# A change to a kernel

A Trainium2 kernel in raw Bass. Each change is traced through the code before it is run; then its result is given, and at the end why.

## The inputs

From the reference program:

~~~python
D_MODEL = 2048
BATCH = 1
SEQ = 256
DEPTH = 2
F32 = jnp.float32
ALPHA = (2.0 * DEPTH) ** 0.25
BETA = (8.0 * DEPTH) ** -0.25
RWKV_HEAD_DIM = 64
RWKV_DIM = D_MODEL // 2
RWKV_HEADS = RWKV_DIM // RWKV_HEAD_DIM
DECAY_LORA = 96
ICL_LORA = 96
GATE_LORA = 256
W_DECAY_SCALE = 0.606531
RWKV_GN_EPS = 64e-5
RWKV_SHIFT_COLS = 3 * RWKV_DIM + DECAY_LORA + ICL_LORA + GATE_LORA
GLA_HEADS = 4
GLA_VDIM = D_MODEL // 2
GLA_KDIM = GLA_VDIM // 2
GLA_DK = GLA_KDIM // GLA_HEADS
GLA_DV = GLA_VDIM // GLA_HEADS
GLA_GATE_LORA = 16
GLA_GATE_NORMALIZER = 16.0
GLA_CHUNK = 64
AB_IN = RWKV_SHIFT_COLS + 2 * GLA_KDIM + GLA_VDIM + GLA_GATE_LORA + GLA_VDIM
AB_OUT = RWKV_DIM + GLA_VDIM
DIFF_HEAD_DIM = 64
DIFF_V_DIM = 2 * DIFF_HEAD_DIM
DIFF_HEADS = D_MODEL // DIFF_V_DIM
DIFF_Q_DIM = DIFF_HEADS * 2 * DIFF_HEAD_DIM
DIFF_VDIM_TOT = DIFF_HEADS * DIFF_V_DIM
Q_BLOCK = 128
ROPE_THETA = 10000.0
D_FF = -(-(8 * D_MODEL) // (3 * 256)) * 256
N_EVEN = (DEPTH + 1) // 2
~~~

The reference program's inputs, by name, type and shape:

~~~text
x: float32 [1, 256, 2048]
c: float32 [1, 2048]
ada_w: float32 [2, 2, 2048, 6144]
ada_b: float32 [2, 2, 6144]
ln_g: float32 [2, 2, 2048]
ln_b: float32 [2, 2, 2048]
ffn_w_in: float32 [2, 2048, 11264]
ffn_w_out: float32 [2, 5632, 2048]
ab_w_in: float32 [1, 2048, 6608]
ab_w_out: float32 [1, 2048, 2048]
rwkv_mu: float32 [1, 3520]
rwkv_w0: float32 [1, 2, 1024]
rwkv_w_up: float32 [1, 2, 96, 1024]
rwkv_a0: float32 [1, 1024]
rwkv_a_up: float32 [1, 96, 1024]
rwkv_g_up: float32 [1, 256, 1024]
rwkv_k_k: float32 [1, 1024]
rwkv_k_a: float32 [1, 1024]
rwkv_r_k: float32 [1, 16, 64]
rwkv_gn_g: float32 [1, 1024]
rwkv_gn_b: float32 [1, 1024]
gla_gate_up: float32 [1, 2, 16, 512]
gla_gate_b: float32 [1, 2, 512]
gla_norm_g: float32 [1, 256]
diff_w_in: float32 [1, 2048, 6144]
diff_w_out: float32 [1, 2048, 2048]
diff_lambda: float32 [1, 4, 64]
diff_subln_g: float32 [1, 128]
~~~

## The kernel

This version passes the check below. Parts that the changes do not touch are left out, as marked.

~~~python
from contextlib import ExitStack
import numpy as np
import concourse.bass as bass
from concourse import mybir
ALU = mybir.AluOpType
ACT = mybir.ActivationFunctionType
F32 = mybir.dt.float32
F32R = mybir.dt.float32r
AX_X = mybir.AxisListType.X
P = 128
D = 2048
SEQ = 256
NT = SEQ // P
KT = D // P
W = 512
# ... lines 16 to 19 left out
RW = D // 2
PAIRS = RW // P
LORA = 96
GATE = 256
Z_WD = 3 * RW
# ... lines 25 to 27 left out
GH = 4
DK = 128
DV = 256
Z_K = Z_Q + GH * DK
Z_V = Z_K + GH * DK
Z_GG = Z_V + GH * DV
GLORA = 16
Z_OG = Z_GG + GLORA
Z = Z_OG + GH * DV
ABC = -(-Z // W)
CH = 64
NCH = SEQ // CH
NU = 2 * NCH
LEVELS = 6
# ... lines 42 to 45 left out
EPS = 1e-5
# ... lines 47 to 49 left out
T_GB, T_NG, T_SUB, T_C = 220, 228, 230, 231
T_ADA = 247
T_N = T_ADA + 192
TABS = (0, 128, 247, 343, 439)
C_ID, C_ONES, C_HEADS, C_SCORE, C_GLA, C_LEVEL, C_RESET, C_COS, C_SIN = (
# ... lines 55 to 66 left out
    same = p[:, None] // CH == p[None, :] // CH
# ... lines 68 to 86 left out
def build_trunk(nc, x_in, c_in, ada_w, ada_b, ln_g, ln_b, ffn_w_in, ffn_w_out, ab_w_in, ab_w_out,
# ... lines 88 to 90 left out
    with ExitStack() as ctx:
        def sb(name, shape, dt=F32, stack=ctx):
            return stack.enter_context(nc.sbuf_tensor("s_" + name, shape, dt))
        def sem(name):
            return ctx.enter_context(nc.semaphore(name))
        cst = sb("cst", [P, C_N])
        tab = sb("tab", [P, T_N])
# ... lines 98 to 102 left out
        small = sb("small", [P, 96])
# ... lines 104 to 109 left out
        xf = xt[:].rearrange("p a d -> p (a d)").rearrange("p (k t) -> p k t", t=SEQ)
# ... lines 111 to 126 left out
        r2 = ExitStack()
# ... lines 128 to 133 left out
        r2 = ExitStack()
        rows = sb("rows", [P, 4, P], stack=r2)
        r2.close()
        r2 = ExitStack()
# ... lines 138 to 169 left out
        R_dec = sb("R_dec", [P, 3, NCH, 2], stack=r2)
        r2.close()
# ... lines 172 to 189 stand in the diff
        A_pT = adawf[:, 2048:2560].rearrange("p (k t) -> p k t", t=SEQ)
        A_qkT = adawf[:, 2560:3584].rearrange("p (b j t) -> p b j t", b=2, t=SEQ)
        A_sq = adawf[:, 3584:3840].rearrange("p (i n) -> p i n", n=P)
# ... lines 193 to 201 stand in the diff
        R_up = rawf[:, 6 * NU * P:6 * NU * P + 5 * P].rearrange("p (a n) -> p a n", n=P)
        R_lora = rawf[:, 6 * NU * P + 5 * P:6 * NU * P + 5 * P + 4 * SEQ].rearrange("p (j t) -> p j t", t=SEQ)
        R_AB = [xf[:, 8 + 4 * b:12 + 4 * b].rearrange("p k (u s n) -> p (k u) s n", s=2, n=CH) for b in range(2)]
# ... lines 205 to 208 left out
        pa = ctx.enter_context(nc.psum_tensor("pa", [P, 2, W], F32))
        pb = ctx.enter_context(nc.psum_tensor("pb", [P, 2, W], F32))
        py = ctx.enter_context(nc.psum_tensor("py", [P, 2, W], F32))
        pt = ctx.enter_context(nc.psum_tensor("pt", [P, 2, W], F32))
# ... lines 213 to 221 stand in the diff
        level_masks = cst[:, C_LEVEL:C_LEVEL + 2 * LEVELS * CH].rearrange("p (d l n) -> p d l n", d=2, l=LEVELS)
        eye2 = cst[:, C_I2:C_I2 + CH]
        def level_mask(lv):
            return level_masks[:, :, lv].unsqueeze(2).to_broadcast((P, 2, NCH, CH))
# ... lines 226 to 269 left out
        v_turned = sem("v_turned")
        uv_ready = sem("uv_ready")
# ... lines 272 to 283 left out
        g_ready = sem("g_ready")
        ab_turned = sem("ab_turned")
        abt_ready = sem("abt_ready")
        q_done = sem("q_done")
        qc_ready = sem("qc_ready")
        first_ready = sem("first_ready")
        bonus_out = sem("bonus_out")
        vc_ready = sem("vc_ready")
        v_done = sem("v_done")
        w_done = sem("w_done")
        wc_ready = sem("wc_ready")
        tail_done = sem("tail_done")
# ... lines 296 to 300 left out
        gg_ready = sem("gg_ready")
        og_ready = sem("og_ready")
        gla_in = sem("gla_in")
        head_done = sem("head_done")
        g_logit = sem("g_logit")
        g_turned = sem("g_turned")
        g_qk = sem("g_qk")
# ... lines 308 to 310 left out
        g_logs = sem("g_logs")
        g_exps = sem("g_exps")
        g_prod = sem("g_prod")
# ... lines 314 to 316 left out
        g_attm = sem("g_attm")
        g_kv = sem("g_kv")
        g_states = sem("g_states")
        g_o = sem("g_o")
        g_sq = sem("g_sq")
        g_var = sem("g_var")
        g_rstd = sem("g_rstd")
        g_on = sem("g_on")
        g_oT = sem("g_oT")
        split_hi = sem("split_hi")
        split_lo = sem("split_lo")
# ... lines 328 to 370 left out
        s_ready = sem("s_ready")
        y_done = sem("y_done")
        y_ready = sem("y_ready")
# ... lines 374 to 384 left out
        def high(act, c, s, width=W):
            act.wait_ge(raw_in[s], c * 16 + (16 * FIRST_JOBS + 16))
            act.wait_ge(unit_done, c * 4 + s + 1)
            act.activation(wh[:, s % 2, :, 0:width], raw[:, s, :, 0:width], ACT.Copy).then_inc(hi_done, 1)
        def low(dve, c, s, width=W):
            dve.wait_ge(hi_done, c * 4 + s + 1)
            dve.tensor_tensor(wl[:, s % 2, :, 0:width], raw[:, s, :, 0:width],
                              wh[:, s % 2, :, 0:width].bitcast(F32), ALU.subtract).then_inc(lo_done, 1)
# ... lines 393 to 426 left out
        def part_cols(pe, g, bank=None):
# ... lines 428 to 435 left out
        def part_store(dve, g, bank=None):
# ... lines 437 to 449 left out
        def cond_store(dve, j, bank=None):
# ... lines 451 to 454 left out
        def multiply(pe, c, s, lhs, bank, width=W, start=True, stop=True, tile0=None, k0=None,
                     free=None):
# ... lines 457 to 472 left out
        def project(pe, c, n, lhs, done, free, bank, width=W, call=None, between=None, ready=None):
# ... lines 474 to 535 left out
        def gate_pe(pe, n, g, bank, late=False):
# ... lines 537 to 610 left out
        def out_sp(sp, c0, wv, first=0):
# ... lines 612 to 614 left out
        def out_act(act, c0, n0, n, ahead=0):
            end_load(act, n)
            for q in range(4):
                for s in range(4):
                    if q or s >= ahead:
                        high(act, c0 + q, s)
                    if q and s == 0:
# ... lines 622 to 624 left out
                        act.activation(ysum[:, 1, (q - 1) * W:q * W], pa[:, 1], ACT.Copy).then_inc(pa_free, 1)
# ... lines 626 to 628 left out
            act.wait_ge(pa_done, n0 + 4)
            act.activation(ysum[:, 0, 3 * W:], pa[:, 0], ACT.Copy).then_inc(pa_free, 1)
            act.wait_ge(unit_done, (c0 + 4) * 4 + 2)
            act.activation(ysum[:, 1, 3 * W:], pa[:, 1], ACT.Copy).then_inc(pa_free, 1)
        def out_dve(dve, c0, n0, n, ahead=0):
            for q in range(4):
                for s in range(4):
                    if q or s >= ahead:
                        low(dve, c0 + q, s)
                    if q and s == 2:
                        if n == 0:
                            dve.wait_ge(x_in_sem, 32)
                        dve.wait_ge(pa_free, 2 + 2 * (n0 + q))
# ... lines 642 to 652 stand in the diff
                x = qkv[:, i, at:at + D // 2].rearrange("p (n c f) -> p n c f", c=2, f=32)
                x1, x2 = x[:, :, 0], x[:, :, 1]
                t1, t2 = A_tmp[:, 0], A_tmp[:, 1]
                def wave(at):
# ... lines 657 to 923 left out
        def _(pool):
# ... lines 925 to 932 left out
            for c in range(PAIRS):
# ... lines 934 to 936 left out
                pool.tensor_tensor(small[:, 24:28], small[:, 16:20], half_neg.to_broadcast((P, NCH)),
# ... lines 938 to 943 stand in the diff
            for h in range(GH):
# ... lines 945 to 973 left out
        def _(act):
# ... lines 975 to 1066 left out
            def turned_ab(t, part):
                act.wait_ge(ab_turned, 2 * t + part + 1)
                bank = (P2, P3)[part]
                act.activation(R_AT[:, t % 2, part * NCH:(part + 1) * NCH].rearrange("p u s n -> p (u s n)"), bank,
                               ACT.Copy).then_inc(abt_ready, 1)
            def turned_v(t):
                act.wait_ge(v_turned, t + 1)
                act.activation(R_VV[:, t % 2].rearrange("p c n -> p (c n)"), P1[:, 0:SEQ], ACT.Copy).then_inc(uv_ready, 1)
            def level_v(t, lv):
                act.wait_ge(v_done, 5 * t + lv + 1)
                act.activation(flat(R_V), L2, ACT.Copy).then_inc(vc_ready, 1)
            def level_w(t, lv):
                act.wait_ge(w_done, 5 * t + lv)
                act.activation(flat(R_WF if lv == LEVELS - 1 else R_W), L3, ACT.Copy).then_inc(wc_ready, 1)
            def chain_x(c, i):
                act.wait_ge(x_done, 4 * c + i + 1)
                act.activation(flat(R_X), C1[:, 0:2 * CH], ACT.Copy).then_inc(xs_ready, 1)
            def chain_u(c, i):
                act.wait_ge(u_done, 4 * c + i + 1)
                act.activation(R_U[:, i:NU - i:NU - 1 - 2 * i], C1[:, 2 * CH:4 * CH].rearrange("p (d n) -> p d n", n=CH),
                               ACT.Copy, scale=-1.0).then_inc(u_ready, 1)
            def output(c):
                act.wait_ge(y_done, c + 1)
                if c:
                    act.wait_ge(ybd_ready, c)
# ... lines 1092 to 1098 stand in the diff
                act.activation(b, b, ACT.Exp, scale=-1.0)
            def gla_ln(pair):
                b = L_b[:, 2 * pair:2 * pair + 2]
                act.activation(b, b, ACT.Ln, bias=1.0).then_inc(g_soft, 1)
            def gla_qk(h):
# ... lines 1104 to 1158 stand in the diff
                    chain_x(c, 1)
                if lev:
# ... lines 1161 to 1207 stand in the diff
                    level_v(n, 0)
# ... lines 1209 to 1235 stand in the diff
            high(act, C_FFN0, 0)
            high(act, C_FFN0, 1)
# ... lines 1238 to 1247 left out
            def turned_qk(h):
# ... lines 1249 to 1251 left out
                act.activation(A_qkT[:, h % 2].rearrange("p j t -> p (j t)"), pt[:, 0], ACT.Copy).then_inc(at_T, 1)
            def exps(h):
# ... lines 1254 to 1256 left out
                for c in range(2):
                    for i in range(NT):
                        m = 2 * c + i
                        act.activation(A_p[:, h % 2, c, i], at_scores_bank(h, c)[:, i * SEQ:(i + 1) * SEQ], ACT.Exp,
                                       scale=0.125, bias=A_s[:, h % 4, 4 + m:5 + m],
                                       accum_out=A_s[:, h % 4, 8 + m:9 + m])
# ... lines 1263 to 1268 left out
            def squares(h):
                act.wait_ge(at_o, h + 1)
                for i in range(NT):
                    act.activation(A_sq[:, i], at_out_bank(h)[:, i * P:(i + 1) * P], ACT.Square,
                                   scale=A_s[:, h % 4, 12 + i:13 + i], accum_out=A_s[:, h % 4, 20 + i:21 + i])
                act.drain().then_inc(at_sq, 1)
            def split_high(m):
                act.wait_ge(at_scaled, 2 * m + 2)
                act.activation(hth[:, 2 * m:2 * m + 2], A_t2[:, m % 2], ACT.Copy).then_inc(at_hi, 1)
# ... lines 1278 to 1298 left out
        def _(dve):
# ... lines 1300 to 1421 left out
            def level_q(t, lv):
                dve.wait_ge(q_done, 5 * t + lv)
                dve.tensor_tensor(R_Q[:].rearrange("p (d c) n -> p d c n", d=2), by_chunk(L1), level_mask(lv),
                                  ALU.mult).then_inc(qc_ready, 1)
            def state(c, i):
# ... lines 1427 to 1437 left out
            def moments(c):
# ... lines 1439 to 1445 left out
                dve.tensor_scalar(small[:, 16:20], R_mv[:, :, 1], GN_EPS, None, ALU.add).then_inc(ys_var, 1)
            def normed(c):
                dve.wait_ge(ys_rstd, c + 1)
                for k in range(NCH):
                    ins = dve.tensor_scalar(R_yn[:, k], R_y[:, k], R_mv[:, k, 0:1], small[:, 24 + k:25 + k],
                                            ALU.subtract, ALU.mult)
                ins.then_inc(ybd_ready, 1)
            def finish(c):
                dve.wait_ge(yt_done, c + 1)
                dve.scalar_tensor_tensor(R_bonus[:, c % 3], P3[:, SEQ:W], tab[:, T_GNG + c:T_GNG + c + 1], R_bonus[:, c % 3],
                                         ALU.mult, ALU.add)
                dve.drain()
                dve.scalar_tensor_tensor(xf[:, c], R_bonus[:, c % 3], tab[:, T_GNB + c:T_GNB + c + 1], R_g[:, c % 4],
                                         ALU.add, ALU.mult).then_inc(tail_done, 1)
# ... lines 1460 to 1466 stand in the diff
                ins = dve.scalar_tensor_tensor(L_b[:, h], L_x[:, h], -1.0, L_x[:, h], ALU.mult, ALU.max)
                dve.drain()
                if h % 2:
                    ins.then_inc(g_x, 1)
                    x = L_x[:, h - 1:h + 1]
                    dve.tensor_scalar(x, x, 0.0, 1.0 / 16, ALU.min, ALU.mult)
            def logs(pair):
# ... lines 1474 to 1478 left out
                for h in range(2):
                    dve.tensor_tensor_scan(b[:, h, 0], reset, x[:, h, 0], 0.0, ALU.mult, ALU.add)
                    ins = dve.tensor_tensor_scan(b[:, h, 1][:, ::-1], reset, x[:, h, 1][:, ::-1], 0.0, ALU.mult, ALU.add)
                ins.then_inc(g_logs, 1)
            def prods(h):
# ... lines 1484 to 1497 stand in the diff
                    mask = cst[:, C_GLA + d * P:C_GLA + (d + 1) * P].unsqueeze(1).to_broadcast((P, NT, P))
                    ins = dve.scalar_tensor_tensor(L_att[:, h % 2, d],
                                                   G_att[:, d * SEQ:(d + 1) * SEQ].rearrange("p (i n) -> p i n", n=P), 3e38,
                                                   mask, ALU.min, ALU.mult)
                ins.then_inc(g_attm, 1)
            def states(h):
                dve.wait_ge(g_kv, h + 1)
                if h:
                    dve.wait_ge(g_o, h)
                for i in range(NCH - 1):
                    for d in range(2):
                        c = i if d == 0 else NCH - 1 - i
                        end = c * CH + (CH - 1 if d == 0 else 0)
# ... lines 1511 to 1517 left out
                dve.drain().then_inc(g_states, 1)
            def gated(h):
                dve.wait_ge(g_rstd, h + 1)
                if h == 0:
# ... lines 1522 to 1536 stand in the diff
                                  hth[:, 2 * g:2 * g + 2].bitcast(F32), ALU.subtract).then_inc(split_lo, 1)
# ... lines 1538 to 1581 stand in the diff
                    unit_keys(n)
                    factors(n)
                if lev:
                    level_q(t, 5)
                if front:
                    masked(n, 0)
                    masked(n, 1)
                    first(n)
                if lev:
                    cond_step(dve, 32 + 2 * t)
# ... lines 1592 to 1624 stand in the diff
            ffn_dve(dve, C_FFN0, 0, 0, 1, 48)
            end_dve(dve, 1, C_DIFF)
# ... lines 1627 to 1654 left out
            def split_low(m):
                dve.wait_ge(at_hi, m + 1)
                dve.tensor_tensor(htl[:, 2 * m:2 * m + 2], A_t2[:, m % 2], hth[:, 2 * m:2 * m + 2].bitcast(F32),
                                  ALU.subtract).then_inc(at_done, 1)
# ... lines 1659 to 1665 left out
            def normed(h):
                dve.wait_ge(at_rstd, h + 1)
                for i in range(NT):
                    ins = dve.tensor_scalar(A_on[:, h // 2 % 2, i, h % 2 * P:h % 2 * P + P],
                                            at_out_bank(h)[:, i * P:(i + 1) * P], A_s[:, h % 4, 18 + i:19 + i], None, ALU.mult)
                ins.then_inc(at_on, 1)
# ... lines 1672 to 1708 left out
        def _(pe):
# ... lines 1710 to 1818 left out
            def turn_v(t):
                pe.wait_ge(g_ready, 4 * t + 4)
                for k in range(NCH):
                    mm = two(unit(P1, k), R_v[:, t % 2, k * CH:(k + 1) * CH], eye2, start=(k == 0))
                mm.then_inc(v_turned, 1)
# ... lines 1824 to 1834 left out
            def level_q(t, lv):
                pe.wait_ge(vc_ready, 5 * t + lv)
                for u in range(NU):
                    mm = two(unit(L1, u), R_GA[:, t % 3, u, 0:CH], R_V[:, u], start=(u == 0))
                mm.then_inc(q_done, 1)
            def level_v(t, lv):
                pe.wait_ge(qc_ready, 5 * t + lv)
                if lv > 1:
                    pe.wait_ge(wc_ready, 5 * t + lv - 1)
                for u in range(NU):
                    mm = two(unit(L2, u), R_W[:, u], R_Q[:, u])
                mm.then_inc(v_done, 1)
            def level_w(t, lv):
                pe.wait_ge(qc_ready, 5 * t + lv)
                if lv > 1:
                    pe.wait_ge(wc_ready, 5 * t + lv - 1)
                for u in range(NU):
                    mm = two(unit(L3, u), R_Q[:, u], R_W[:, u])
                mm.then_inc(w_done, 1)
# ... lines 1854 to 1868 left out
            def chain_u(c, i):
                if i == 0:
                    pe.wait_ge(wc_ready, 5 * c + 5)
                pe.wait_ge(xs_ready, 4 * c + i + 1)
                for d, k, u in chunks(i):
                    mm = two(unit(C1, 2 + d), R_WF[:, u], R_X[:, d], start=(d == 0))
                mm.then_inc(u_done, 1)
            def chain_s(c, i):
# ... lines 1877 to 1884 left out
            def outputs(c):
# ... lines 1886 to 1893 left out
                mm.then_inc(y_done, 1)
            def bonus(n):
                pe.wait_ge(q_ready, n + 1)
                if n > 1:
# ... lines 1898 to 1980 stand in the diff
                    for i in range(NT):
# ... lines 1982 to 2015 stand in the diff
                if chain:
# ... lines 2017 to 2083 stand in the diff
            turn_pe(pe, 1)
            ffn_pe(pe, C_FFN0, 0, 0, 1, 48)
            turn_pe(pe, 2)
            project(pe, C_DIFF, 17 + FG, (hth, htl), pa_done, pa_free, pa, call=2)
# ... lines 2088 to 2093 left out
            pe.matmul(pb[:, 1, 0:1], ones[0:1, :], A_lam[0:1, 261:262], start=True, stop=True).then_inc(lam_mm, 1)
# ... lines 2095 to 2103 left out
            def scores(h):
# ... lines 2105 to 2171 left out
~~~

## The check

Each version is built for the chip and then run in the instruction-level simulator with its race detector on. The run must end, and the outputs must be finite and agree with the reference within bounds. A version can fail by a data race, a semaphore race, a deadlock, NaN or inf, wrong values, a read of memory that it has not written, or a refusal by the build. The simulator fills memory that was never written with NaN and refuses most reads of bytes that still belong to an earlier tile.

## Change 1, to the kernel above

~~~diff
--- before.py
+++ after.py
@@ -172,18 +172,12 @@
         r2 = ExitStack()
         L_up = sb("L_up", [P, 2, GH * DK], stack=r2)
         L_gg = sb("L_gg", [P, SEQ], stack=r2)
-        L_x = sb("L_x", [P, GH, 2, SEQ], stack=r2)
-        L_b = sb("L_b", [P, GH, 2, SEQ], stack=r2)
-        L_qk = sb("L_qk", [P, 2, 2, SEQ], stack=r2)
-        L_pad = sb("L_pad", [P, 1792], stack=r2)
+        L_pad = sb("L_pad", [P, 768], stack=r2)
         L_qb = sb("L_qb", [P, 2, 2, SEQ], stack=r2)
-        L_kb = sb("L_kb", [P, 2, 2, SEQ], stack=r2)
-        L_kd = sb("L_kd", [P, 2, 2, SEQ], stack=r2)
+        L_pad2 = sb("L_pad2", [P, 264], stack=r2)
+        L_qk = sb("L_qk", [P, GH, 2, SEQ], stack=r2)
+        L_pad3 = sb("L_pad3", [P, 760], stack=r2)
         L_kdt = sb("L_kdt", [P, 2, 2, NT, P], stack=r2)
-        L_att = sb("L_att", [P, 2, 2, NT, P], stack=r2)
-        L_S = sb("L_S", [P, 2, NCH - 1, DV], stack=r2)
-        L_o = sb("L_o", [P, 2, NT, DV], stack=r2)
-        L_sq = sb("L_sq", [P, NT, DV], stack=r2)
         r2.close()
         adawf = adaw[:].rearrange("p s d -> p (s d)")
         A_p = adawf[:, 0:2048].rearrange("p (b c i k) -> p b c i k", b=2, c=2, i=NT)
@@ -193,9 +187,17 @@
         A_s = adawf[:, 3840:3936].rearrange("p (b m) -> p b m", b=4)
         A_on = wide[:, 0:1024].rearrange("p (b i n) -> p b i n", b=2, i=NT)
         A_t2 = wide[:, 1024:2048].rearrange("p (b h t) -> p b h t", b=2, h=2)
+        L_x = z[:, 0, 0:GH * 2 * SEQ].rearrange("p (h d t) -> p h d t", d=2, t=SEQ)
+        L_b = z[:, 1, 0:GH * 2 * SEQ].rearrange("p (h d t) -> p h d t", d=2, t=SEQ)
+        L_kb = z[:, 0, GH * 2 * SEQ:Z_WD].rearrange("p (b d t) -> p b d t", b=2, t=SEQ)
+        L_kd = z[:, 1, GH * 2 * SEQ:Z_WD].rearrange("p (b d t) -> p b d t", b=2, t=SEQ)
+        L_att = adawf[:, 0:1024].rearrange("p (b d i n) -> p b d i n", b=2, d=2, n=P)
+        L_S = adawf[:, 1024:2560].rearrange("p (d c n) -> p d c n", d=2, n=DV)
+        L_o = adawf[:, 2560:3584].rearrange("p (b i n) -> p b i n", b=2, n=DV)
+        L_sq = adawf[:, 3584:4096].rearrange("p (i n) -> p i n", n=DV)
         A_lam = hold[:, NT * 3 * D:NT * 3 * D + 4 * 64 + 8]
         A_tmp = htmp[:].rearrange("p a b t -> p (a b t)").rearrange("p (m n f) -> p m n f", m=2, f=32)
-        L_e1, L_e2, L_e3 = L_x[:, 0:2], L_x[:, 2], L_x[:, 3]
+        L_e1, L_e3 = L_x[:, 0:2], L_x[:, 2:4]
         rawf = raw[:].rearrange("p a k w -> p (a k w)")
         R_KR = rawf[:, 0:3 * NU * P].rearrange("p (b u n) -> p b u n", b=3, n=P)
         R_GA = rawf[:, 3 * NU * P:6 * NU * P].rearrange("p (b u n) -> p b u n", b=3, n=P)
@@ -213,9 +215,10 @@
         L1, L2, L3 = py[:, 0], pt[:, 0], pa[:, 0]
         C1, C2 = pb[:, 0], pb[:, 1]
         P1, P2, P3 = py[:, 1], pt[:, 1], pa[:, 1]
-        G_gate, G_qk, G_att, G_kdt, G_out, G_turn = (pt[:, 0], pa[:, 0]), pt[:, 0], py[:, 0], pa[:, 0], pa[:, 1], pt[:, 1]
-        G_kv = {(0, 0): pb[:, 0, 0:DV], (0, 2): pb[:, 0, DV:2 * DV], (0, 1): pb[:, 1, 0:DV], (1, 3): pb[:, 1, DV:2 * DV],
-                (1, 2): py[:, 1, 0:DV], (1, 1): pa[:, 0, 0:DV]}
+        G_gate, G_qk = (P2, P1, P3, P2), (L2, L1, L2, P2)
+        G_att, G_kdt, G_out, G_turn = py[:, 0], pa[:, 0], (py[:, 1], pb[:, 0]), pb[:, 1]
+        G_kv = {(0, 0): pt[:, 0, 0:DV], (0, 2): pt[:, 0, DV:2 * DV], (0, 1): pt[:, 1, 0:DV], (1, 3): pt[:, 1, DV:2 * DV],
+                (1, 2): pa[:, 0, 0:DV], (1, 1): pa[:, 1, 0:DV]}
         ident = cst[:, C_ID:C_ID + P]
         ones = cst[:, C_ONES:C_ONES + P]
         heads1 = cst[:, C_HEADS:C_HEADS + P]
@@ -642,11 +645,17 @@
                         end_block(dve, n, q - 1)
             dve.wait_ge(pa_free, 2 + 2 * (n0 + 4))
             end_block(dve, n, 3)
-        def out_pe(pe, c0, n0, n, ready=None):
+        def out_pe(pe, c0, n0, n, ready=None, last=None):
+            def between(q, s):
+                if last is not None and q == 0 and s == 0:
+                    last()
+                if last is not None and q == 0 and s == 2:
+                    pe.wait_ge(head_done, GH)
+                if 0 <= 4 * q + s - 1 < 4:
+                    gate_pe(pe, n, 4 * q + s - 1, pb[:, (s - 1) % 2])
             for q in range(4):
                 project(pe, c0 + q, n0 + q, (hth, htl), pa_done, pa_free, pa, ready=None if q else ready,
-                        between=lambda s, q=q: gate_pe(pe, n, 4 * q + s - 1, pb[:, (s - 1) % 2])
-                        if 0 <= 4 * q + s - 1 < 4 else None)
+                        between=lambda s, q=q: between(q, s))
         def rotate(pool, j, half):
             for i in range(NT):
                 at = j * D + half * (D // 2)
@@ -938,6 +947,8 @@
                                    ALU.pow).then_inc(ys_rstd, 1)
             def gla_norm(h):
                 pool.wait_ge(g_sq, h + 1)
+                if h:
+                    pool.wait_ge(g_on, h)
                 pool.tensor_scalar(small[:, 28:30], small[:, 28:30], 1.0 / DV, EPS, ALU.mult, ALU.add)
                 pool.drain()
                 pool.tensor_tensor(small[:, 32:34], small[:, 28:30], half_neg.to_broadcast((P, NT)), ALU.pow).then_inc(g_rstd, 1)
@@ -1092,7 +1103,7 @@
                 act.activation(flat(R_y), C1[:, SEQ:W], ACT.Copy).then_inc(y_ready, 1)
             def gla_gate_act():
                 act.wait_ge(gg_turned, 1)
-                act.activation(L_gg[0:GLORA], G_att[0:GLORA, 0:SEQ], ACT.Copy).then_inc(gg_ready, 1)
+                act.activation(L_gg[0:GLORA], P1[0:GLORA, 0:SEQ], ACT.Copy).then_inc(gg_ready, 1)
             def gla_exp(pair):
                 act.wait_ge(g_x, pair + 1)
                 b = L_b[:, 2 * pair:2 * pair + 2]
@@ -1104,55 +1115,71 @@
                 act.wait_ge(g_turned, h + 1)
                 if h == 0:
                     act.wait_ge(ab_ready, PAIRS)
+                act.activation(L_qk[:, h].rearrange("p j t -> p (j t)"), G_qk[h], ACT.Copy).then_inc(g_qk, 1)
+            def gla_exps(h):
+                act.wait_ge(g_logs, h // 2 + 1)
+                if h < 2:
+                    act.wait_ge(g_logs, 2)
                 if h >= 2:
                     act.wait_ge(g_prod, h - 1)
-                act.activation(L_qk[:, h % 2].rearrange("p j t -> p (j t)"), G_qk, ACT.Copy).then_inc(g_qk, 1)
-            def gla_exps(h):
-                act.wait_ge(g_logs, 2)
-                if h:
-                    act.wait_ge(g_prod, h)
-                if h >= 2:
                     act.wait_ge(g_states, h - 1)
                 act.activation(L_e1[:, h % 2], L_b[:, h], ACT.Exp)
-                act.activation(L_e2, L_b[:, h], ACT.Exp, scale=-1.0)
                 for d in range(2):
                     for c in range(NCH):
                         end = c * CH + (CH - 1 if d == 0 else 0)
-                        ins = act.activation(L_e3[:, d, c * CH:(c + 1) * CH], L_b[:, h, d, c * CH:(c + 1) * CH], ACT.Exp,
-                                             scale=-1.0, bias=L_b[:, h, d, end:end + 1])
-                ins.then_inc(g_exps, 1)
+                        act.activation(L_e3[:, h % 2, d, c * CH:(c + 1) * CH], L_b[:, h, d, c * CH:(c + 1) * CH], ACT.Exp,
+                                       scale=-1.0, bias=L_b[:, h, d, end:end + 1])
+                act.drain()
+                act.activation(L_b[:, h], L_b[:, h], ACT.Exp, scale=-1.0).then_inc(g_exps, 1)
             def gla_kdt(h):
                 act.wait_ge(g_kdt_done, h + 1)
                 act.activation(L_kdt[:, h % 2].rearrange("p d i n -> p (d i n)"), G_kdt, ACT.Copy).then_inc(g_kdt, 1)
             def gla_squares(h):
                 act.wait_ge(g_o, h + 1)
-                if h == 0:
-                    act.wait_ge(tail_done, PAIRS)
+                if h:
+                    act.wait_ge(g_rstd, h)
                 for i in range(NT):
-                    act.activation(L_sq[:, i], G_out[:, i * DV:(i + 1) * DV], ACT.Square, accum_out=small[:, 28 + i:29 + i])
+                    act.activation(L_sq[:, i], G_out[h % 2][:, i * DV:(i + 1) * DV], ACT.Square,
+                                   accum_out=small[:, 28 + i:29 + i])
                 act.drain().then_inc(g_sq, 1)
+            def gla_head(h):
+                act.wait_ge(g_oT, h + 1)
+                for j in range(2):
+                    ins = act.activation(xf[:, 8 + 2 * h + j], G_turn[:, j * SEQ:(j + 1) * SEQ], ACT.Identity,
+                                         scale=tab[:, T_NG + j:T_NG + j + 1])
+                ins.then_inc(head_done, 1)
             def split_high(g):
                 if g >= 4:
                     act.wait_ge(head_done, g - 3)
+                elif g == 0:
+                    act.wait_ge(tail_done, PAIRS)
                 act.activation(hth[:, 2 * g:2 * g + 2], xf[:, 2 * g:2 * g + 2], ACT.Copy).then_inc(split_hi, 1)
+            def out_gate(i):
+                act.activation(z[:, i, Z_OG:Z], z[:, i, Z_OG:Z], ACT.Silu).then_inc(og_ready, 1)
             load_up(0)
             for t in range(-2, PAIRS + 1):
                 c, n, m = t - 1, t + 1, t + 2
                 lev, chain, front = 0 <= t < PAIRS, 0 <= c < PAIRS, 0 <= n < PAIRS
                 if chain:
                     chain_x(c, 0)
+                if t == PAIRS - 1:
+                    gla_gate_act()
                 if lev:
                     level_v(t, 1)
                 if t == PAIRS:
-                    gla_gate_act()
+                    gla_qk(2)
                 if chain:
                     chain_u(c, 0)
+                if t == PAIRS:
+                    gla_qk(3)
                 if front:
                     rates(n)
                     if m < PAIRS:
                         load_up(m)
                 if lev:
                     level_w(t, 1)
+                if t == PAIRS - 1:
+                    out_gate(0)
                 if front:
                     square(n)
                 if chain:
@@ -1161,47 +1188,60 @@
                     level_v(t, 2)
                 if chain:
                     chain_u(c, 1)
+                if t == PAIRS - 1:
+                    out_gate(1)
+                if t == PAIRS:
+                    gla_exps(0)
                 if lev:
                     level_w(t, 2)
+                if t == PAIRS - 1:
+                    gla_exp(0)
                 if front:
                     norm_ln(n)
                 if chain:
                     chain_x(c, 2)
                 if lev:
                     level_v(t, 3)
-                if t == PAIRS:
-                    gla_exp(0)
                 if chain:
                     chain_u(c, 2)
                 if front:
                     norm_exp(n)
                 if lev:
                     level_w(t, 3)
+                if t == PAIRS - 1:
+                    gla_exp(1)
                 if front:
                     exps(n)
                 if chain:
                     chain_x(c, 3)
-                if lev:
+                if lev and t < PAIRS - 1:
                     turned_ab(t, 0)
+                if lev:
                     level_v(t, 4)
-                if t == PAIRS:
-                    gla_exp(1)
                 if chain:
                     chain_u(c, 3)
-                if lev:
+                if lev and t < PAIRS - 1:
                     turned_ab(t, 1)
+                if lev:
                     level_w(t, 4)
+                if t == PAIRS - 1:
+                    turned_ab(t, 0)
+                if lev:
                     turned_v(t)
+                if t == PAIRS - 1:
+                    turned_ab(t, 1)
+                if lev:
                     level_w(t, 5)
-                if t == PAIRS:
-                    act.drain()
+                if t == PAIRS - 1:
+                    gla_qk(0)
+                    gla_qk(1)
                     gla_ln(0)
                     gla_ln(1)
+                if t == PAIRS:
+                    gla_kdt(0)
+                    gla_exps(1)
                 if chain:
                     output(c)
-                if t == PAIRS - 1:
-                    for i in range(NT):
-                        act.activation(z[:, i, Z_OG:Z], z[:, i, Z_OG:Z], ACT.Silu).then_inc(og_ready, 1)
                 if m < PAIRS:
                     z_copy(m)
                 if front:
@@ -1209,27 +1249,25 @@
                 if m < PAIRS:
                     z_own(m)
                     decays(m)
-            gla_qk(0)
-            gla_exps(0)
-            gla_qk(1)
-            gla_exps(1)
             for h in range(GH):
+                gla_squares(h)
+                if h + 1 < GH:
+                    gla_kdt(h + 1)
+                if h + 2 < GH:
+                    gla_exps(h + 2)
                 if h:
-                    gla_squares(h - 1)
-                gla_kdt(h)
-                if h + 2 < GH:
-                    gla_qk(h + 2)
-                    gla_exps(h + 2)
-            act.wait_ge(g_o, GH)
-            split_high(0)
-            split_high(1)
-            gla_squares(GH - 1)
-            high(act, 13, 0)
-            split_high(2)
-            split_high(3)
+                    gla_head(h - 1)
+                if h < 2:
+                    split_high(2 * h)
+                    split_high(2 * h + 1)
+                if h == 2:
+                    split_high(4)
+                    high(act, 13, 0)
+            split_high(5)
+            split_high(6)
             high(act, 13, 1)
-            for g in range(4, 8):
-                split_high(g)
+            gla_head(GH - 1)
+            split_high(7)
             act.wait_ge(split_lo, 8)
             act.dma_start(xt[:], x_in[0].rearrange("(i p) d -> p i d", p=P)).then_inc(x_in_sem, 16)
             out_act(act, 13, 13, 0, ahead=2)
@@ -1460,7 +1498,7 @@
             def logits(h):
                 dve.wait_ge(g_gate, h + 1)
                 for d in range(2):
-                    ins = dve.tensor_scalar(L_x[:, h, d], G_gate[h % 2][:, d * SEQ:(d + 1) * SEQ],
+                    ins = dve.tensor_scalar(L_x[:, h, d], G_gate[h][:, d * SEQ:(d + 1) * SEQ],
                                             tab[:, T_GB + d * GH + h:T_GB + d * GH + h + 1], None, ALU.add)
                 ins.then_inc(g_logit, 1)
                 dve.drain()
@@ -1484,14 +1522,14 @@
                 dve.wait_ge(g_qk, h + 1)
                 dve.wait_ge(g_exps, h + 1)
                 if h == 0:
-                    dve.wait_ge(y_done, PAIRS)
+                    dve.wait_ge(v_turned, PAIRS)
                 if h >= 2:
                     dve.wait_ge(g_o, h - 1)
-                q2 = L_qk[:, h % 2, 0:1].to_broadcast((P, 2, SEQ))
-                k2 = L_qk[:, h % 2, 1:2].to_broadcast((P, 2, SEQ))
+                q2 = L_qk[:, h, 0:1].to_broadcast((P, 2, SEQ))
+                k2 = L_qk[:, h, 1:2].to_broadcast((P, 2, SEQ))
                 dve.scalar_tensor_tensor(L_qb[:, h % 2], q2, float(DK) ** -0.5, L_e1[:, h % 2], ALU.mult, ALU.mult)
-                dve.tensor_tensor(L_kb[:, h % 2], k2, L_e2, ALU.mult)
-                dve.tensor_tensor(L_kd[:, h % 2], k2, L_e3, ALU.mult).then_inc(g_prod, 1)
+                dve.tensor_tensor(L_kb[:, h % 2], k2, L_b[:, h], ALU.mult)
+                dve.tensor_tensor(L_kd[:, h % 2], k2, L_e3[:, h % 2], ALU.mult).then_inc(g_prod, 1)
             def attended(h):
                 dve.wait_ge(g_att, h + 1)
                 for d in range(2):
@@ -1522,15 +1560,9 @@
                     dve.wait_ge(og_ready, 2)
                 for i in range(NT):
                     at = Z_OG + h * DV
-                    ins = dve.scalar_tensor_tensor(L_o[:, h % 2, i], G_out[:, i * DV:(i + 1) * DV], small[:, 32 + i:33 + i],
+                    ins = dve.scalar_tensor_tensor(L_o[:, h % 2, i], G_out[h % 2][:, i * DV:(i + 1) * DV], small[:, 32 + i:33 + i],
                                                    z[:, i, at:at + DV], ALU.mult, ALU.mult)
                 ins.then_inc(g_on, 1)
-            def head_out(h):
-                dve.wait_ge(g_oT, h + 1)
-                for j in range(2):
-                    ins = dve.tensor_scalar(xf[:, 8 + 2 * h + j], G_turn[:, j * SEQ:(j + 1) * SEQ],
-                                            tab[:, T_NG + j:T_NG + j + 1], None, ALU.mult)
-                ins.then_inc(head_done, 1)
             def split_low(g):
                 dve.wait_ge(split_hi, g + 1)
                 dve.tensor_tensor(htl[:, 2 * g:2 * g + 2], xf[:, 2 * g:2 * g + 2],
@@ -1538,44 +1570,51 @@
             for t in range(-2, PAIRS + 2):
                 c, n, p = t - 1, t + 1, t - 2
                 lev, chain, front, tail = 0 <= t < PAIRS, 0 <= c < PAIRS, 0 <= n < PAIRS, 0 <= p < PAIRS
+                gla = t == PAIRS - 1
+                if t > PAIRS:
+                    break
                 if t == PAIRS:
-                    dve.wait_ge(v_turned, PAIRS)
+                    logs(0)
+                if lev:
+                    level_q(t, 1)
+                if gla:
+                    normed(p)
                     logits(0)
-                if t == PAIRS + 1:
-                    prods(0)
-                if lev:
-                    level_q(t, 1)
                 if front:
                     shifts(n)
                     mix(n)
                 if chain:
                     state(c, 0)
-                if t == PAIRS:
+                if tail and not gla:
+                    normed(p)
+                if lev:
+                    level_q(t, 2)
+                if gla:
                     logits(1)
-                if tail:
-                    normed(p)
-                if lev:
-                    level_q(t, 2)
+                    logits(2)
+                    logits(3)
+                    state(c, 1)
                 if front:
                     sums(n)
                     clamp(n)
                 if tail:
                     finish(p)
-                if lev:
+                if lev and not gla:
                     masked(t, 2)
-                if chain:
+                if chain and not gla:
                     state(c, 1)
                 if t == PAIRS:
-                    logits(2)
+                    logs(1)
                 if lev:
                     level_q(t, 3)
+                if gla:
+                    masked(t, 2)
+                if lev:
                     masked(t, 3)
                 if front:
                     keys(n)
                 if chain:
                     state(c, 2)
-                if t == PAIRS:
-                    logits(3)
                 if lev:
                     level_q(t, 4)
                 if front:
@@ -1592,33 +1631,34 @@
                 if front:
                     bonus(n)
                 if t == PAIRS:
-                    logs(0)
+                    prods(0)
+                    attended(0)
+                    prods(1)
                 if chain:
                     moments(c)
                 if lev:
                     cond_step(dve, 33 + 2 * t)
-                if t == PAIRS:
-                    logs(1)
-            attended(0)
-            prods(1)
-            states(0)
-            for h in range(1, GH):
-                attended(h)
-                gated(h - 1)
+            for h in range(GH):
+                states(h)
+                if h == 0:
+                    normed(PAIRS - 1)
                 if h + 1 < GH:
-                    prods(h + 1)
-                states(h)
-                head_out(h - 1)
-            split_low(0)
-            split_low(1)
-            low(dve, 13, 0)
-            gated(GH - 1)
-            split_low(2)
-            split_low(3)
-            head_out(GH - 1)
+                    attended(h + 1)
+                if h == 0:
+                    finish(PAIRS - 1)
+                if h + 2 < GH:
+                    prods(h + 2)
+                gated(h)
+                if h < 2:
+                    split_low(2 * h)
+                    split_low(2 * h + 1)
+                if h == 2:
+                    split_low(4)
+                    low(dve, 13, 0)
+            split_low(5)
+            split_low(6)
             low(dve, 13, 1)
-            for g in range(4, 8):
-                split_low(g)
+            split_low(7)
             out_dve(dve, 13, 13, 0, ahead=2)
             end_dve(dve, 0, C_FFN0)
             turn_dve(dve, 1)
@@ -1898,83 +1938,96 @@
                     pe.wait_ge(s_ready, 3 * (n - 1))
                 pe.matmul(C2[:, SEQ:W], heads1, R_rkr[:], start=True, stop=True).then_inc(bonus_done, 1)
             def gla_low():
-                pe.wait_ge(qc_ready, 5 * PAIRS)
+                pe.wait_ge(uv_ready, PAIRS - 1)
                 for i in range(NT):
-                    mm = pe.transpose(G_att[0:GLORA, i * P:(i + 1) * P], z[:, i, Z_GG:Z_OG], ident)
+                    mm = pe.transpose(P1[0:GLORA, i * P:(i + 1) * P], z[:, i, Z_GG:Z_OG], ident)
                 mm.then_inc(gg_turned, 1)
             def gla_gate(h):
                 if h == 0:
                     pe.wait_ge(gg_ready, 1)
                     pe.wait_ge(gla_in, 16)
-                    pe.wait_ge(vc_ready, 5 * PAIRS)
-                    pe.wait_ge(wc_ready, 5 * PAIRS)
-                if h >= 2:
-                    pe.wait_ge(g_logit, h - 1)
+                    pe.wait_ge(g_ready, 4 * PAIRS - 3)
+                elif h == 2:
+                    pe.wait_ge(g_ready, 4 * PAIRS - 2)
+                elif h == 3:
+                    pe.wait_ge(g_logit, 1)
                 for d in range(2):
-                    mm = pe.matmul(G_gate[h % 2][:, d * SEQ:(d + 1) * SEQ], L_up[0:GLORA, d, h * DK:(h + 1) * DK],
+                    mm = pe.matmul(G_gate[h][:, d * SEQ:(d + 1) * SEQ], L_up[0:GLORA, d, h * DK:(h + 1) * DK],
                                    L_gg[0:GLORA], start=True, stop=True)
                 mm.then_inc(g_gate, 1)
             def gla_turn(h):
                 if h == 0:
-                    pe.wait_ge(g_logit, 3)
+                    pe.wait_ge(vc_ready, 5 * PAIRS)
+                elif h == 1:
+                    pe.wait_ge(qc_ready, 5 * PAIRS)
+                elif h == 2:
+                    pe.wait_ge(g_qk, 1)
                 else:
-                    pe.wait_ge(g_qk, h)
+                    pe.wait_ge(abt_ready, 2 * PAIRS - 1)
                 for j in range(2):
                     for i in range(NT):
                         at = Z_Q + (j * GH + h) * DK
-                        mm = pe.transpose(G_qk[:, j * SEQ + i * P:j * SEQ + (i + 1) * P], z[:, i, at:at + DK], ident)
+                        mm = pe.transpose(G_qk[h][:, j * SEQ + i * P:j * SEQ + (i + 1) * P], z[:, i, at:at + DK], ident)
                 mm.then_inc(g_turned, 1)
             def gla_scores(h):
                 pe.wait_ge(g_prod, h + 1)
+                if h:
+                    pe.wait_ge(g_attm, h)
+                else:
+                    pe.wait_ge(g_qk, 2)
                 for d in range(2):
                     for i in range(NT):
                         ts_ = slice(i * P, (i + 1) * P)
                         mm = pe.matmul(G_att[:, (d * NT + i) * P:(d * NT + i + 1) * P], L_kb[:, h % 2, d, ts_],
                                        L_qb[:, h % 2, d, ts_], start=True, stop=True)
                 mm.then_inc(g_att, 1)
-                if h == 0:
-                    pe.wait_ge(g_logit, GH)
+            def gla_turn_k(h):
+                if h:
+                    pe.wait_ge(g_states, h)
+                else:
+                    pe.wait_ge(wc_ready, 5 * PAIRS)
                 for d in range(2):
                     for i in range(NT):
                         mm = pe.transpose(G_kdt[:, (d * NT + i) * P:(d * NT + i + 1) * P],
                                           L_kd[:, h % 2, d, i * P:(i + 1) * P], ident)
                 mm.then_inc(g_kdt_done, 1)
             def gla_kv(h):
+                if h == 0:
+                    pe.wait_ge(g_qk, GH)
+                if h < 2:
+                    pe.wait_ge(tail_done, PAIRS - 1 + h)
                 pe.wait_ge(g_kdt, h + 1)
-                if h == 0:
-                    pe.wait_ge(y_ready, PAIRS)
-                    pe.wait_ge(s_ready, 3 * PAIRS)
-                    pe.wait_ge(uv_ready, PAIRS)
-                else:
-                    pe.wait_ge(g_states, h)
                 for (d, c), bank in G_kv.items():
                     r = slice(c % 2 * CH, c % 2 * CH + CH)
                     at = Z_V + h * DV
                     mm = pe.matmul(bank, L_kdt[r, h % 2, d, c // 2], z[r, c // 2, at:at + DV], start=True, stop=True)
                 mm.then_inc(g_kv, 1)
-            def gla_out(h):
+            def gla_inner(h):
                 pe.wait_ge(g_attm, h + 1)
                 if h == 0:
-                    pe.wait_ge(tail_done, PAIRS)
+                    pe.wait_ge(uv_ready, PAIRS)
+                elif h == 1:
+                    pe.wait_ge(y_ready, PAIRS)
                 else:
-                    pe.wait_ge(g_on, h)
+                    pe.wait_ge(g_on, h - 1)
                 at = Z_V + h * DV
                 for i in range(NT):
                     for d in range(2):
-                        pe.matmul(G_out[:, i * DV:(i + 1) * DV], L_att[:, h % 2, d, i], z[:, i, at:at + DV],
+                        pe.matmul(G_out[h % 2][:, i * DV:(i + 1) * DV], L_att[:, h % 2, d, i], z[:, i, at:at + DV],
                                   start=(i == 0 and d == 0), stop=True, skip_group_check=True)
+            def gla_cross(h):
                 pe.wait_ge(g_states, h + 1)
                 for d in range(2):
                     for i in range(1, NCH):
                         c = i if d == 0 else NCH - 1 - i
-                        mm = pe.matmul(G_out[c % 2 * CH:c % 2 * CH + CH, c // 2 * DV:c // 2 * DV + DV],
+                        mm = pe.matmul(G_out[h % 2][c % 2 * CH:c % 2 * CH + CH, c // 2 * DV:c // 2 * DV + DV],
                                        L_qb[:, h % 2, d, c * CH:(c + 1) * CH], L_S[:, d, i - 1], start=False, stop=True,
                                        skip_group_check=True)
                 mm.then_inc(g_o, 1)
             def gla_turn_out(h):
                 pe.wait_ge(g_on, h + 1)
                 if h == 0:
-                    pe.wait_ge(abt_ready, 2 * PAIRS)
+                    pe.wait_ge(s_ready, 3 * PAIRS)
                 else:
                     pe.wait_ge(head_done, h)
                 for j in range(2):
@@ -1982,34 +2035,41 @@
                         mm = pe.transpose(G_turn[:, j * SEQ + i * P:j * SEQ + (i + 1) * P],
                                           L_o[:, h % 2, i, j * P:(j + 1) * P], ident)
                 mm.then_inc(g_oT, 1)
-            for t in range(-2, PAIRS + 2):
+            for t in range(-2, PAIRS + 1):
+                gla = t == PAIRS - 1
                 c, n, m = t - 1, t + 1, t + 2
                 lev, chain, front = 0 <= t < PAIRS, 0 <= c < PAIRS, 0 <= n < PAIRS
                 if lev:
                     level_q(t, 1)
                 if chain:
                     chain_x(c, 0)
+                if gla:
+                    gla_low()
                 if t == PAIRS:
-                    gla_low()
+                    gla_turn(2)
                 if front:
                     up_rates(n)
                 if lev:
                     level_v(t, 1)
                 if chain:
                     chain_u(c, 0)
+                if t == PAIRS:
+                    gla_turn(3)
                 if lev:
                     level_w(t, 1)
-                if t == PAIRS:
+                if gla:
                     gla_gate(0)
                     gla_gate(1)
+                    gla_gate(2)
                 if chain:
                     chain_s(c, 0)
-                if lev:
+                if lev and not gla:
                     scores(t, 2)
+                if lev:
                     level_q(t, 2)
                 if chain:
                     chain_x(c, 1)
-                if n >= 0:
+                if n >= 0 and not gla:
                     head_sums(n, t - 2)
                 if lev:
                     level_v(t, 2)
@@ -2017,67 +2077,88 @@
                     chain_u(c, 1)
                 if lev:
                     level_w(t, 2)
+                if gla:
+                    gla_gate(3)
+                    pe.wait_ge(g_logit, 3)
+                    head_sums(n, t - 2)
+                if chain:
+                    chain_s(c, 1)
+                if lev and not gla:
+                    scores(t, 3)
+                if lev:
+                    level_q(t, 3)
+                if chain:
+                    chain_x(c, 2)
+                if lev and not gla:
+                    turn_ab(t, 0)
+                if lev:
+                    level_v(t, 3)
+                if chain:
+                    chain_u(c, 2)
+                if lev:
+                    level_w(t, 3)
+                if gla:
+                    pe.wait_ge(g_logit, GH)
+                    scores(t, 2)
+                    scores(t, 3)
+                if chain:
+                    chain_s(c, 2)
+                if lev and not gla:
+                    turn_ab(t, 1)
+                if lev:
+                    level_q(t, 4)
+                if chain:
+                    chain_x(c, 3)
+                if lev and not gla:
+                    turn_v(t)
+                if lev:
+                    level_v(t, 4)
+                if chain:
+                    chain_u(c, 3)
                 if t == PAIRS:
-                    gla_gate(2)
-                if chain:
-                    chain_s(c, 1)
-                if lev:
-                    scores(t, 3)
-                    level_q(t, 3)
-                if chain:
-                    chain_x(c, 2)
-                if lev:
+                    gla_scores(0)
+                    gla_turn_k(0)
+                if lev:
+                    level_w(t, 4)
+                if gla:
                     turn_ab(t, 0)
-                    level_v(t, 3)
-                if chain:
-                    chain_u(c, 2)
-                if lev:
-                    level_w(t, 3)
-                if t == PAIRS:
-                    gla_gate(3)
-                if chain:
-                    chain_s(c, 2)
-                if lev:
+                    turn_v(t)
                     turn_ab(t, 1)
-                    level_q(t, 4)
-                if chain:
-                    chain_x(c, 3)
-                if lev:
-                    turn_v(t)
-                    level_v(t, 4)
-                if t == PAIRS:
-                    gla_turn(0)
-                if chain:
-                    chain_u(c, 3)
-                if lev:
-                    level_w(t, 4)
+                if lev:
                     level_q(t, 5)
                 if front:
                     scores(n, 0)
                     scores(n, 1)
                 if lev:
                     level_w(t, 5)
+                if gla:
+                    gla_turn(0)
+                    gla_turn(1)
                 if chain:
                     outputs(c)
                 if front:
                     bonus(n)
-                if t == PAIRS:
-                    gla_turn(1)
                 if m < PAIRS:
                     z_turn(m)
                     up_decays(m)
                 if front:
                     first(n)
+            gla_kv(0)
             for h in range(GH):
-                gla_scores(h)
+                gla_inner(h)
+                if h + 1 < GH:
+                    gla_scores(h + 1)
+                gla_cross(h)
+                if h == 0:
+                    head_sums(PAIRS + 2, PAIRS - 1)
+                if h + 1 < GH:
+                    gla_turn_k(h + 1)
                 if h:
                     gla_turn_out(h - 1)
-                gla_kv(h)
-                if h + 2 < GH:
-                    gla_turn(h + 2)
-                gla_out(h)
-            gla_turn_out(GH - 1)
-            out_pe(pe, 13, 13, 0, ready=split_lo)
+                if h + 1 < GH:
+                    gla_kv(h + 1)
+            pe.wait_ge(tail_done, PAIRS)
+            out_pe(pe, 13, 13, 0, ready=split_lo, last=lambda: gla_turn_out(GH - 1))
             part_cols(pe, 2)
             pe.sem_inc(pb_free, 2)
             pe.sem_inc(py_free, 2)
~~~

### Trace

1. Hunks in order.
 - L_* layout: L_x, L_b, L_kb, L_kd go onto `z`; L_att, L_S, L_o, L_sq onto `adawf`; L_qk gets four slots; L_qb, L_kdt move.
 - PSUM: G_gate, G_qk, G_out, G_turn, G_kv get new banks.
 - out_pe gains `last`; gla_norm gains `g_on`.
 - ACT: gate copy from P1, exps in place on L_b, `gla_head` new, loop reordered, `act.drain()` before gla_ln removed.
 - DVE: logits at t=7, prods waits `v_turned`, head_out removed, loop reordered.
 - PE: gla_* split, new waits, loop ends at t=8.

2. Layout in columns (PAIRS=8). Old: L_up 0..1024, L_gg ..1280, L_x ..3328, L_b ..5376, L_qk ..6400, pad ..8192. New: L_qb 2048..3072, L_qk 3336..5384, L_kdt 6144..7168. The R_* offsets are left out. Does L_kdt meet live R data? The old pad of 1792 equals R_g (4 slots of 256) plus R_bonus (3 slots). If R_g comes first, kdt(0) covers R_g slot 0 and kdt(1) slots 1 and 2; pair 7 sits in slot 3, from 7168. kdt(1) follows `gla_kv(0)`, which waits `tail_done` 7, so pairs through 6 are finished. That arrangement fits exactly, but the order is not printed.

3. z reuse. L_x is z[:,0,0:2048], L_b z[:,1,0:2048]; kb and kd take 2048..3072. Z_WD = 3072, so the gate, q, k, v and out-gate columns lie above. Last reads of the first 3072 columns are z_turn's with m=7 at t=5; logits(0) writes at t=7 after `g_gate`, which is behind those PE instructions.

4. Removed drain. gla_exp writes L_b, gla_ln reads it. Is the same-engine read-after-write open? gla_exp(1) precedes level_v(7,4), whose increment brings `vc_ready` to 40. PE gla_turn(0) does `pe.wait_ge(vc_ready, 5 * PAIRS)`, increments g_turned, and ACT gla_qk(0) waits for it before gla_ln. ACT is strict FIFO in the Trainium skill's PSUM page, and the semaphore round trip stands between. Closed.

5. PSUM at t=7.
 - gla_low uses P1 after `uv_ready` 7 (turned_v(6)).
 - gate(0) on P2 waits g_ready 29, after masked(7,0); gate(1) on P1 is behind gg_ready; gate(2) on P3 waits 30; gate(3) on P2 waits g_logit 1.
 - head_sums(8,5) on P3 waits g_logit 3; scores(7,2) and (7,3) wait g_logit 4. turn_v(7) on P1 waits g_ready 32, behind logits(1) on DVE.
 - gla_turn(0) on L2 waits vc 40, turn(1) on L1 waits qc 40, turn(2) on L2 waits g_qk 1, turn(3) on P2 waits abt_ready 15, which turned_ab(7,0) reaches. The vc and qc waits agree with five counts per pair.

6. Does t=7 deadlock? DVE: level_q(7,1), normed(5), logits(0), state(6,0), level_q(7,2), logits(1..3), state(6,1). PE reaches gate(0..2) after level_w(7,1), which needs only the first level_q. logits(3) needs gate(3), after level_w(7,2), whose qc comes before logits(1). PE's wait for g_logit 3 needs logits(2), already past gate(2). ACT gla_exp(0) waits g_x 1 from logits(1), gla_exp(1) g_x 2 from logits(3); neither needs later ACT work. No cycle.

7. t=8. ACT gla_exps(0) waits g_logs 2; logs(1) follows state(7,1), which needs ACT chain_u(7,1), earlier on ACT. prods(0) follows state(7,2); PE scores(0) and turn_k(0) follow chain_u(7,3); ACT kdt(0) then exps(1); DVE prods(1) then moments(7). Orders agree.

8. Head loop banks. kv(0) on pt, pa waits g_qk 4, tail_done 7, g_kdt 1. cross(0) waits g_states 1 before head_sums(10,7) rewrites P3; kv(1) waits tail_done 8. inner(0) on py1 waits uv_ready 8; inner(1) on pb0 waits y_ready 8; inner(2) waits g_on 1. turn_k(h) waits g_states h. turn_out(0) on pb1 waits s_ready 24, later ones head_done. Every overwritten bank has its reader's semaphore.

9. Data buffers. exps(2) waits g_prod 1 and g_states 1 before rewriting e1 and e3; for h<2 it waits g_logs 2, since L_x holds scan input. The in-place Exp on L_b has a drain before it. prods(2) waits g_o 1. attended(2) follows g_att 3, behind inner(0) on PE. L_S is held by g_o. small[:,28:30] is held by g_rstd, small[:,32:34] by g_on. xf 8.. was R_AB; gla_head writes after PE transposes past all chain work.

10. End. ACT: squares(3), head(2), split 5, 6, high(13,1), head(3), split 7. PE: tail_done 8, project s=0, then `last()` = turn_out(3). unit_done starts 2 ahead (the closing wait in out_act is `(c0 + 4) * 4 + 2`), so high(13,1), wanting 54, needs only the earlier 52 units. s=3 needs head 3, turned at s=0. gate_pe at s=1 uses pb0, after g_on 4; at s=2 pb1, after `head_done` GH. Closes, provided project's left-out `ready` wait is per s, as the interleaved splits suggest.

11. adawf reuse. L_att is first written by attended(0) at t=8; the last printed cond_step is 33+14=47 at t=7, earlier on DVE. Does a load for a step from 48 arrive while GLA uses the slots? No DMA into adaw is printed, and the issuing lines are left out. No printed line shows such a load; the doubt stays.

12. Operands: gla_head is an ACT Identity with a [P,1] scale from PSUM to SBUF, fp32; prods and gated take at most one PSUM input; matmul halves at partitions 0 and 64 are as before. Legal.

13. Weighing: no printed line fails on any schedule. The riskiest new access is the adawf placement, ordered after cond_step 47 by attended(0)'s wait on `g_att`, which follows prods(0) on DVE, with a prefetch unseen; next L_kdt over R data. A fault there would be a data race. The forecast is a pass with moderate confidence.

Verdict before the run: it passes the check (chance of passing: 66 in 100).

### Result

The version passed the check. It also gave the right result on a Trainium2 chip.

## Why change 1 passed

A near version failed with a data race:

~~~text
PsumBankConflict: PSUM bank conflict (core 0): PE WRITE(pa) and the earlier PE WRITE(pa) both use PSUM bank 0, partitions 0-31, and nothing orders them: the earlier instruction is PE instruction #5075 and engine PE is only synchronized with PE instructions through #5026. PSUM collision: two Tensor Engine matmuls from different row tiles (stationary operands at SBUF partitions 0 and 64, tiling mode 64x128) write the same PSUM bank quadrant (partitions 0-127 and 0-127) without ordering. The PE array runs different row tiles of one tiling mode concurrently; on trn2 this is NRT error 1004 (PSUM_COLLISION) at 4 or more fp32 columns per matmul and silently wrong sums at 1-2 columns.
[cut]
~~~

From that version to this one:

~~~diff
--- before.py
+++ after.py
@@ -219,5 +219,5 @@
         G_att, G_kdt, G_out, G_turn = py[:, 0], pa[:, 0], (py[:, 1], pb[:, 0]), pb[:, 1]
         G_kv = {(0, 0): pt[:, 0, 0:DV], (0, 2): pt[:, 0, DV:2 * DV], (0, 1): pt[:, 1, 0:DV], (1, 3): pt[:, 1, DV:2 * DV],
-                (1, 2): pa[:, 0, DV:2 * DV], (1, 1): pa[:, 0, 0:DV]}
+                (1, 2): pa[:, 0, 0:DV], (1, 1): pa[:, 1, 0:DV]}
         ident = cst[:, C_ID:C_ID + P]
         ones = cst[:, C_ONES:C_ONES + P]
@@ -1995,4 +1995,6 @@
                 if h == 0:
                     pe.wait_ge(g_qk, GH)
+                if h < 2:
+                    pe.wait_ge(tail_done, PAIRS - 1 + h)
                 pe.wait_ge(g_kdt, h + 1)
                 for (d, c), bank in G_kv.items():
@@ -2147,7 +2149,7 @@
                 if h + 1 < GH:
                     gla_scores(h + 1)
+                gla_cross(h)
                 if h == 0:
                     head_sums(PAIRS + 2, PAIRS - 1)
-                gla_cross(h)
                 if h + 1 < GH:
                     gla_turn_k(h + 1)
~~~

The easiest place to break is the bank map of `gla_kv`. Its operands are cut by `r = slice(c % 2 * CH, c % 2 * CH + CH)`, so even `c` starts at SBUF partition 0 and odd `c` at 64: two row tiles. The message and the Trainium skill's PSUM page agree on the rule: different row tiles of one tiling mode may not write one bank quadrant unordered, and issue order on PE does not separate them.

The near version put (1, 2) and (1, 1) in the two halves of `pa[:, 0]`; those adjacent matmuls fit the message, with 64-row stationary operands at partitions 0 and 64, each writing all 128 partitions of `pa` bank 0. Here `(1, 2): pa[:, 0, 0:DV], (1, 1): pa[:, 1, 0:DV]` separates them. `pt[:, 0]` holds c = 0 and 2, `pt[:, 1]` holds c = 1 and 3, so each bank gets one row tile. The kernel before the change kept (1, 2) in `py` bank 1, apart from (1, 1).

The move brings in `P3`, which `finish` reads. So `pe.wait_ge(tail_done, PAIRS - 1 + h)` waits for 7, then 8, and `gla_cross(0)`, which waits for `g_states` 1, now precedes `head_sums(PAIRS + 2, PAIRS - 1)`. Dropping those two alone: not run.

The trace in hindsight. Step 8 decided it: it closes the readers of the `pt` and `pa` banks with `g_states`, `tail_done` 7 and 8, and the new place of `gla_cross`. It asked only about readers, so the row-tile risk in `G_kv` between PE writes was never tested; step 12 notes halves at partitions 0 and 64 without pairing them with banks. Step 2 guessed the order of R_g and R_bonus, step 10 how `project` uses `ready`, and step 11 left adaw loads open; all rest on left-out lines. For the checked run, the result settles these doubts in favour of the pass.

To carry over. When PSUM outputs of half-partition matmuls are moved between banks, list each bank's writers by the start partition of their SBUF operands as well as its readers, since two row tiles of one tiling mode in one bank quadrant need an ordering beyond PE issue order.
